# A change to a kernel

A Trainium2 kernel in raw Bass. Each change is traced through the code before it is run; then its result is given, and at the end why.

## The inputs

From the reference program:

~~~python
D_MODEL = 1024
BATCH = 1
SEQ = 256
DEPTH = 2
CONV_WIDTH = 512
CONV_HEADS = 8
CONV_HEAD_DIM = CONV_WIDTH // CONV_HEADS
CONV_K = 3
GMLP_WIDTH = 512
GMLP_HEADS = 4
GMLP_HEAD_DIM = GMLP_WIDTH // GMLP_HEADS
CHUNK = 128
MIX_WIDTH = CONV_WIDTH + GMLP_WIDTH
IN_PROJ_WIDTH = 3 * CONV_WIDTH + 2 * GMLP_WIDTH
D_FF_DENSE = 2816
N_EXPERTS = 8
TOP_K = 2
D_FF_EXPERT = 3584
N_DENSE = (DEPTH + 1) // 2
N_MOE = DEPTH // 2
ALPHA = (2 * DEPTH) ** 0.25
BETA = (8 * DEPTH) ** -0.25
LN_EPS = 1e-5
RMS_EPS = 1e-6
kernel_name = "hybrid_conv_sgu_moe_deepnorm"
_drawn_inputs = setup_inputs
def setup_inputs(seed: int = 0) -> dict:
    key = jax.random.key(seed)
    ks = jax.random.split(key, 24)
    n = jax.random.normal
    f32 = jnp.float32
    return {
        "x": n(ks[0], (BATCH, SEQ, D_MODEL), f32),
        "w_in": n(ks[1], (DEPTH, D_MODEL, IN_PROJ_WIDTH), f32) * D_MODEL ** -0.5,
        "conv_w": n(ks[2], (DEPTH, CONV_K, CONV_WIDTH), f32) * CONV_K ** -0.5,
        "v_g": 1.0 + 0.01 * n(ks[3], (DEPTH, GMLP_WIDTH), f32),
        "v_b": 0.01 * n(ks[4], (DEPTH, GMLP_WIDTH), f32),
        "w_s": n(ks[5], (DEPTH, GMLP_HEADS, CHUNK, CHUNK), f32) * CHUNK ** -0.5,
        "b_s": 1.0 + 0.01 * n(ks[6], (DEPTH, GMLP_HEADS, CHUNK), f32),
        "out_g": 1.0 + 0.01 * n(ks[7], (DEPTH, MIX_WIDTH), f32),
        "w_out": n(ks[8], (DEPTH, MIX_WIDTH, D_MODEL), f32) * (BETA * MIX_WIDTH ** -0.5),
        "ln1_g": 1.0 + 0.01 * n(ks[9], (DEPTH, D_MODEL), f32),
        "ln1_b": 0.01 * n(ks[10], (DEPTH, D_MODEL), f32),
        "ln2_g": 1.0 + 0.01 * n(ks[11], (DEPTH, D_MODEL), f32),
        "ln2_b": 0.01 * n(ks[12], (DEPTH, D_MODEL), f32),
        "w_gate": n(ks[13], (N_DENSE, D_MODEL, D_FF_DENSE), f32) * D_MODEL ** -0.5,
        "w_up": n(ks[14], (N_DENSE, D_MODEL, D_FF_DENSE), f32) * D_MODEL ** -0.5,
        "w_down": n(ks[15], (N_DENSE, D_FF_DENSE, D_MODEL), f32) * (BETA * D_FF_DENSE ** -0.5),
        "w_router": n(ks[16], (N_MOE, D_MODEL, N_EXPERTS), f32) * D_MODEL ** -0.5,
        "we_gate": n(ks[17], (N_MOE, N_EXPERTS, D_MODEL, D_FF_EXPERT), f32) * D_MODEL ** -0.5,
        "we_up": n(ks[18], (N_MOE, N_EXPERTS, D_MODEL, D_FF_EXPERT), f32) * D_MODEL ** -0.5,
        "we_down": n(ks[19], (N_MOE, N_EXPERTS, D_FF_EXPERT, D_MODEL), f32) * (BETA * D_FF_EXPERT ** -0.5),
    }
def setup_inputs(seed=0):
    import zlib
    import numpy as np
    out = dict(_drawn_inputs(seed))
    spreads = {}
    factors = {'v_g': 8.0,
     'v_b': 8.0,
     'b_s': 8.0,
     'out_g': 8.0,
     'ln1_g': 3.076,
     'ln1_b': 2.963,
     'ln2_g': 3.458,
     'ln2_b': 3.134}
    for name, (base, spread) in spreads.items():
        noise = np.random.default_rng([zlib.crc32(name.encode()), seed]).standard_normal(out[name].shape)
        drawn = base * np.exp(spread * noise) if base else spread * noise
        out[name] = __import__('jax').numpy.asarray(drawn.astype(out[name].dtype))
    for name, factor in factors.items():
        out[name] = (out[name] * factor).astype(out[name].dtype)
    return out
~~~

## The kernel

This version passes the check below. Parts that the changes do not touch are left out, as marked.

~~~python
import concourse.bass as bass
from concourse import mybir
from contextlib import ExitStack
P = 128
BANK = 512
DEPTH = 2
ALPHA = (2 * DEPTH) ** 0.25
LN_EPS = 1e-5
RMS_EPS = 1e-6
TINY = 2.0 ** -126
TOP_K = 2
def hybrid_trunk_kernel(nc, x_in, w_in, conv_w, v_g, v_b, w_s, b_s, out_g, w_out, ln1_g, ln1_b, ln2_g, ln2_b,
# ... lines 13 to 18 left out
    X = mybir.AxisListType.X
    ds = bass.ds
    _, TOK, D = x_in.shape
    NT = TOK // P
    KD = D // P
# ... lines 24 to 28 left out
    E = we_gate.shape[1]
# ... lines 30 to 34 left out
    PARTS = 4
# ... lines 36 to 49 left out
    OTHERS = E - 1
# ... lines 51 to 55 left out
    FIRST = ((0, 0, 2), (0, 2, 4), (0, 4, 6), (0, 6, 8), (1, 0, 4), (1, 4, 8))
    def dense_gate(j):
        return DENSE_AT + (3 * j - 1 if j else 0)
    def dense_up(j):
# ... lines 60 to 66 stand in the diff
    def light(i):
        return ORDER[i] == "L"
    def number(i):
        return ORDER[:i + 1].count(ORDER[i])
    def expert_step(i):
        return divmod(number(i) - 1, 2)
    def units(kind, k):
        return [i for i in range(N_UNITS) if ORDER[i] == kind and expert_step(i)[0] == k]
    def rank(kind, k):
        return k if kind == "L" else LIGHTS + k - 1
    def first_row(kind, k):
# ... lines 78 to 94 stand in the diff
        return sum(2 if FETCHED[f][0] == "H" else 1 for _, f in VISITS[:j])
    def heavy_chunks(j):
        return sum(2 for _, f in VISITS[:j] if FETCHED[f][0] == "H")
# ... lines 98 to 101 left out
    def kind_chunks(i):
        return sum(chunks(j) for j in range(i) if light(j) == light(i))
    def halves_before(i):
# ... lines 105 to 111 stand in the diff
        if visit_at(i) is None:
            order = order.replace("V", "")
        if visit_at(i) is None or FETCHED[VISITS[visit_at(i)][1]][0] == "L":
# ... lines 115 to 117 left out
    for unit in range(N_UNITS):
        rows_of_kind = {"g": iter(range(KD)), "u": iter(range(KD)), "d": iter(range(2 * KD))}
        for c in order_in(unit):
            if c in rows_of_kind:
                which, of = {"g": ("gate", unit), "u": ("up", unit), "d": ("down", unit - 1)}[c]
                PLACE[which, of, next(rows_of_kind[c])] = MOE_AT + len(PLACE)
    for pair in range(DOWNS[ORDER[-1]]):
        PLACE["down", N_UNITS - 1, pair] = MOE_AT + len(PLACE)
    MOE_PIECES = len(PLACE)
    IN_ORDER = sorted(PLACE, key=PLACE.get)
    assert MOE_PIECES == sum(2 * KD + DOWNS[kind] for kind in ORDER)
    def gate_piece(i, pair):
        return PLACE["gate", i, pair]
    def up_piece(i, pair):
        return PLACE["up", i, pair]
    def down_piece(i, pair):
        return PLACE["down", i, pair]
# ... lines 135 to 138 left out
    def last_down(i):
        return down_piece(i, DOWNS[ORDER[i]] - 1)
# ... lines 141 to 158 left out
    def slot_of(p):
# ... lines 160 to 174 left out
    with ctx:
        def sb(name, shape, dt=f32):
            return ctx.enter_context(nc.sbuf_tensor(name, shape, dt))
        def sem(name):
            return ctx.enter_context(nc.semaphore(name))
# ... lines 180 to 192 left out
        before = sb("before", [P, P], f32r)
# ... lines 194 to 198 left out
        slot_iota = sb("slot_iota", [P, TOK])
# ... lines 200 to 205 left out
        expert_of = numbers[:, 24:24 + OTHERS]
# ... lines 207 to 274 left out
        first_oh = small[:, 48:64].rearrange("p (n e) -> p n e", n=NT)
        second_oh = small[:, 64:80].rearrange("p (n e) -> p n e", n=NT)
        tmp_e = small[:, 80:96].rearrange("p (n e) -> p n e", n=NT)
        combine = small[:, 112:128].rearrange("p (n e) -> p n e", n=NT)
        place = small[:, 128:144]
        slot_of = small[:, 144:162].rearrange("p (n e) -> p n e", n=NT)
        gap = small[:, 170:172]
        exp_gap = small[:, 172:174]
        g_first = small[:, 174:176]
        g_second = small[:, 176:178]
        den = small[:, 178:180]
# ... lines 286 to 288 left out
        key = ranking[:, 0:E]
        ranks = ranking[:, 8:8 + OTHERS]
        below = ranking[:, 16:16 + OTHERS ** 2].rearrange("p (e f) -> p e f", e=OTHERS)
        at_rank = ranking[:, 72:72 + OTHERS ** 2].rearrange("p (q e) -> p q e", q=OTHERS)
        ranked = ranking[:, 128:128 + NT * OTHERS ** 2].rearrange("p (n q e) -> p n q e", n=NT, q=OTHERS)
        slot_at = ranking[:, 232:232 + NT * OTHERS].rearrange("p (n q) -> p n q", n=NT)
        expert_at = ranking[:, 248:248 + OTHERS]
# ... lines 296 to 309 left out
        accp = ctx.enter_context(nc.psum_tensor("accp", [P, 4, BANK], f32))
# ... lines 311 to 325 left out
        slot_filled = [sem(f"slot_filled{i}") for i in range(len(MOE_SLOTS))]
        rows_copied, h_turned = sem("rows_copied"), sem("h_turned")
        vrows_reloaded, ln_reloaded = sem("vrows_reloaded"), sem("ln_reloaded")
        hi_done, split_done, piece_used = sem("hi_done"), sem("split_done"), sem("piece_used")
        x_loaded = [[sem(f"x_loaded{n}{half}") for half in range(2)] for n in range(NT)]
        first_filled = [sem(f"first_filled{c}") for c in range(len(FIRST))]
        first_hi, first_split, v0_done = sem("first_hi"), sem("first_split"), sem("v0_done")
        ws_loaded, chan_loaded, vrows_loaded, bs_loaded, ln_loaded, wr_loaded = (
            sem(n) for n in ("ws_loaded", "chan_loaded", "vrows_loaded", "bs_loaded", "ln_loaded",
                             "wr_loaded"))
        ident_zero, ident_ready, consts_ready, before_ones, ws_masked, mean_conv_ready = (
            sem(n) for n in ("ident_zero", "ident_ready", "consts_ready", "before_ones", "ws_masked",
                             "mean_conv_ready"))
        x_transposed, ws_transposed, chan_transposed = sem("x_transposed"), sem("ws_transposed"), sem("chan_transposed")
        wsT_ready, chan_ready, xT_hi_ready, xT_ready = (
            sem(n) for n in ("wsT_ready", "chan_ready", "xT_hi_ready", "xT_ready"))
        z_done, v_gelu, v_var, v_rstd, v_ready, cg_ready, q_ready, zb_ready, y_conv_raw = (
            sem(n) for n in ("z_done", "v_gelu", "v_var", "v_rstd", "v_ready", "cg_ready", "q_ready", "zb_ready",
                             "y_conv_raw"))
        u_gelu, y_gmlp_raw, conv_square, conv_square_hi, conv_squared, gmlp_square, gmlp_square_hi, gmlp_squared = (
            sem(n) for n in ("u_gelu", "y_gmlp_raw", "conv_square", "conv_square_hi", "conv_squared", "gmlp_square",
                             "gmlp_square_hi", "gmlp_squared"))
        cg_copied, q_copied, q_summed, y_conv_copied, y_conv_summed = (
            sem(n) for n in ("cg_copied", "q_copied", "q_summed", "y_conv_copied", "y_conv_summed"))
        gate_copied, gate_summed, up_copied, up_summed = (
            sem(n) for n in ("gate_copied", "gate_summed", "up_copied", "up_summed"))
        conv_mean, gmlp_mean, rms_log, rms_ready, y_normed, y_hi_ready, y_ready = (
            sem(n) for n in ("conv_mean", "gmlp_mean", "rms_log", "rms_ready", "y_normed", "y_hi_ready", "y_ready"))
        sum_done, ln_var, ln_rstd, ln_norm = (sem(n) for n in ("sum_done", "ln_var", "ln_rstd", "ln_norm"))
        centred_ready, rows_copied_dve = sem("centred_ready"), sem("rows_copied_dve")
        router_consts, consts_rounded, bias_summed, bias_spread, bias_ready, pos_kept = (
            sem(n) for n in ("router_consts", "consts_rounded", "bias_summed", "bias_spread", "bias_ready", "pos_kept"))
        silu_ready, h_whole, h_hi_ready, h_ready = (sem(n) for n in ("silu_ready", "h_whole", "h_hi_ready", "h_ready"))
        logits_done, gap_ready, gap_exp, mask_ready, pos_done, pick_ready, x_hi_ready, x_lo_ready = (
            sem(n) for n in ("logits_done", "gap_ready", "gap_exp", "mask_ready", "pos_done", "pick_ready", "x_hi_ready", "x_lo_ready"))
        gathered, xg_hi_ready, xg_lo_ready, xg_turned, xg_rounded, xg_done = (
            sem(n) for n in ("gathered", "xg_hi_ready", "xg_lo_ready", "xg_turned", "xg_rounded", "xg_done"))
        tokens_written, tokens_summed, tokens_known, tokens_loaded = (
            sem(n) for n in ("tokens_written", "tokens_summed", "tokens_known", "tokens_loaded"))
        slots_written, slots_read = sem("slots_written"), sem("slots_read")
        e_silu, e_h, e_hT, e_hT_hi, e_hT_lo, ys_kept, ys_written, scattered, acc_added = (
# ... lines 367 to 373 stand in the diff
        over_silu, over_h, over_hT, over_hT_hi, over_hT_lo, over_rounded, over_ys, over_scattered, over_added = (
            sem(n) for n in ("over_silu", "over_h", "over_hT", "over_hT_hi", "over_hT_lo", "over_rounded", "over_ys",
                             "over_scattered", "over_added"))
        last_kept = sem("last_kept")
        row_mean, row_squares, out_scaled, out_ready = (
            sem(n) for n in ("row_mean", "row_squares", "out_scaled", "out_ready"))
        over_sums = sem("over_sums")
        out_written, dve_step = sem("out_written"), sem("dve_step")
# ... lines 382 to 419 left out
        def _(sp):
            def load(p, src):
                if EARLIER[p] is not None:
                    sp.wait_ge(*freed(EARLIER[p]))
                elif SLOTS[p] == RING:
                    sp.wait_ge(zb_ready, DEPTH)
                elif SLOTS[p] == RING + 1:
                    sp.wait_ge(ln_norm, transposed(2, 1, 1))
                sp.dma_start(raw_of(p).rearrange("p (k f) -> p k f", k=src.shape[1]), src).then_inc(
# ... lines 429 to 445 left out
            def small_inputs(i):
                if i == 2:
                    sp.dma_start(ws_raw, w_s.rearrange("l h t s -> t (l h) s")).then_inc(ws_loaded, 16)
                if i == 1:
                    for j, a in enumerate((v_g, v_b)):
                        sp.dma_start(v_rows[:, j, :], a[0].partition_broadcast(P)).then_inc(vrows_loaded, 16)
                if i == 3:
                    sp.dma_start(bs_rows[:], b_s.partition_broadcast(P)).then_inc(bs_loaded, 16)
                if i == 4:
                    for j, a in enumerate((ln1_g, ln1_b)):
                        sp.dma_start(ln_rows[:, j, :], a[0].partition_broadcast(P)).then_inc(ln_loaded, 16)
                    sp.dma_start(wr[:], w_router[0].rearrange("(k p) e -> p k e", p=P)).then_inc(wr_loaded, 16)
            def load_x(n):
                for half in range(2):
                    cols = slice(half * BANK, (half + 1) * BANK)
                    sp.dma_start(x[:, n, cols], x_in[0, n * P:(n + 1) * P, cols]).then_inc(x_loaded[n][half], 16)
            def load_first(p):
                src = columns(w_in[0], 3 * CW + GW + p * HALF)
                dst = raw[:, p, :].rearrange("p (k f) -> p k f", k=KD)
                for c, (piece, k0, k1) in enumerate(FIRST):
                    if piece == p:
                        sp.dma_start(dst[:, k0:k1, :], src[:, k0:k1, :]).then_inc(first_filled[c], 16)
# ... lines 468 to 472 left out
            for half in range(2):
                p = DENSE_AT + half
                sp.wait_ge(*split_of(p - RING))
                dst = raw[:, p % RING, :].rearrange("p (k i f) -> p k i f", k=KD // 2, i=2)
                for i, w in enumerate((w_gate, w_up)):
                    sp.dma_start(dst[:, :, i, :], half_rows(w[0], half, 0, HALF)).then_inc(slot_filled[p % RING], 16)
# ... lines 479 to 489 left out
                if (kind, k) == ("H", 0):
                    return w[0, 0, r0:r0 + n * P].rearrange("(p j) d -> p j d", j=n)
                return w[0, ds(ranked_expert[rank(kind, k)], 1), r0:r0 + n * P].rearrange("o (p j) d -> p (o j) d", j=n)
# ... lines 493 to 499 stand in the diff
                    if light(i):
                        r0, n = (FEW_BLOCKS * (2 * s + pair // 4) + 2 * (pair % 4)) * P, len(few_blocks(pair % 4))
                    else:
                        r0, n = (BLOCKS * s + 2 * pair) * P, 2
                    load(down_piece(i, pair), expert_part(we_down, ORDER[i], k, r0, n))
                else:
                    w = we_gate if which == "gate" else we_up
                    load(PLACE[which, i, pair],
                         expert_rows(w, ORDER[i], k)[:, pair:pair + 1, s * UNIT:(s + 1) * UNIT])
            for i, (n, cols) in enumerate(OUT_PARTS):
                sp.wait_ge(out_ready, i + 1)
                sp.dma_start(out[0, n * P:(n + 1) * P, cols], x[:, n, cols]).then_inc(out_written, 16)
            sp.wait_ge(out_written, 16 * len(OUT_PARTS))
        @block.gpsimd
        def _(pool):
# ... lines 515 to 566 left out
            def write_rows(j):
                kind, k = KEPT[j]
                r0 = first_row(kind, k)
                pool.wait_ge(ys_kept, j + 1)
                if kind == "L":
                    for rows, cols in zip(HALVES, LAST):
                        pool.dma_start(slot_rows[r0:r0 + FEW, cols], ys_rows[rows, 0:BANK]).then_inc(ys_written, 16)
                else:
                    pool.dma_start(slot_rows[r0:r0 + P, :], ys_rows[:]).then_inc(ys_written, 16)
            def fetch_tokens(f):
                pool.wait_ge(tokens_known, f // 2 + 1)
                if f == 0:
                    pool.wait_ge(tokens_written, 16 * NT)
                else:
                    pool.wait_ge(xg_turned, visit_chunks(visits_before(f)))
                count = FEW if FETCHED[f][0] == "L" else P
                nc.gpsimd.indirect_dma_start(more_rows[0:count, :], None, token_rows, bass.IndirectOffsetOnAxis(
                    ap=token_of[0:count, f:f + 1], axis=0)).then_inc(tokens_loaded, 16)
            for n in range(NT):
                pool.wait_ge(ln_norm, transposed(2, n, 1))
                pool.dma_start(token_rows[n * P:(n + 1) * P, :], x[:, n, :]).then_inc(tokens_written, 16)
# ... lines 588 to 595 stand in the diff
            for j in range(ALL_ROWS):
                if j >= TOP_K:
                    pool.wait_ge(piece_used, upto(last_up(units("H", 2)[-1])))
                nc.gpsimd.indirect_dma_start(rows_in[j], None, slot_rows, bass.IndirectOffsetOnAxis(
# ... lines 600 to 605 left out
        def _(act):
# ... lines 607 to 613 left out
            def split_hi(p):
# ... lines 615 to 617 left out
                if p >= PARTS:
                    act.wait_ge(piece_used, upto(SPLIT[SPLIT_NUMBER[p] - PARTS]))
# ... lines 620 to 623 left out
            def used(p):
                act.wait_ge(piece_used, upto(p))
# ... lines 626 to 777 left out
            nc.scalar.activation(exp_gap, gap, ACT.Exp).then_inc(gap_exp, 1)
# ... lines 779 to 783 left out
            def round_h(i, c):
# ... lines 785 to 787 left out
                if light(i):
                    nc.scalar.copy(hT_few[:, to], hT_bank[:, 0:len(blocks) * P]).then_inc(few_hT, 1)
                else:
                    nc.scalar.copy(hT_hi[:, to], hT_bank[:, 0:len(blocks) * P]).then_inc(e_hT_hi, 1)
            def keep_ys(j):
                kind, k = KEPT[j]
                used(last_down(units(kind, k)[-1]))
                if j:
                    act.wait_ge(ys_written, rows_written(j))
                if kind == "L":
                    nc.scalar.copy(ys_rows[:, 0:BANK], few_sum).then_inc(ys_kept, 1)
                else:
                    nc.scalar.copy(ys_rows[:], y_sum).then_inc(ys_kept, 1)
# ... lines 801 to 803 left out
            def round_tokens(j, c):
                _, f = VISITS[j]
# ... lines 806 to 817 left out
            split_next = [MOE_AT + PARTS]
            def splits_to(p):
                while split_next[0] <= min(p, MOE_AT + MOE_PIECES - 1):
                    split_hi(split_next[0])
                    split_next[0] += 1
            for i in range(N_UNITS):
                if kept_in(i - 1) is not None:
                    keep_ys(kept_in(i - 1))
                p, turned = gate_piece(i, 0) - 1, 0
                for c in order_in(i):
# ... lines 828 to 833 stand in the diff
                                scale_tokens(i - 1)
                    elif c == "T":
                        round_h(i - 1, turned)
                        turned += 1
                    elif c in "VW":
                        round_tokens(visit_at(i), "VW".index(c))
                    elif c == "K":
                        copy_pick()
            for c in range(chunks(N_UNITS - 1)):
                round_h(N_UNITS - 1, c)
            def keep_last():
                used(MOE_AT + MOE_PIECES - 1)
                act.wait_ge(acc_added, added(ALL_ROWS))
                nc.scalar.copy(last_rows_in, few_sum).then_inc(last_kept, 1)
            def finish_variances():
                used(MOE_AT + MOE_PIECES - 1)
                for n in range(NT):
                    row_variance(3, n, raw[:, 0, 0:D])
            def overflow(e):
# ... lines 853 to 857 left out
                def round_piece(j):
                    act.wait_ge(over_loaded, e * (16 * E_PIECES) + 16 * (j + 1))
                    if j >= PARTS:
                        act.wait_ge(over_used, over_piece(e, j - PARTS))
                    nc.scalar.copy(w_hi[:, j % PARTS, :], raw[:, j % 2, :]).then_inc(over_hi, 1)
# ... lines 863 to 902 left out
        def _(dve):
            steps = [0]
            def step(ins):
                steps[0] += 1
                ins.then_inc(dve_step, 1)
                dve.wait_ge(dve_step, steps[0])
# ... lines 909 to 919 left out
            def used(p):
                dve.wait_ge(piece_used, upto(p))
# ... lines 922 to 937 left out
            def negative_mean(n):
                nc.vector.tensor_scalar(neg_mean[:, n:n + 1], row_sums[:, 2 * n:2 * n + 1],
                                        row_sums[:, 2 * n + 1:2 * n + 2], -1.0 / D, ALU.add, ALU.mult).then_inc(row_mean, 1)
# ... lines 941 to 951 left out
            def centre(number, n):
                dve.wait_ge(row_mean, NT * number + n + 1)
                for half in range(2):
                    cols = slice(half * BANK, (half + 1) * BANK)
                    nc.vector.scalar_tensor_tensor(out=centred[:, n, cols], in0=x[:, n, cols],
                                                   scalar=neg_mean[:, n:n + 1], in1=ln_rows[:, 0, cols],
                                                   op0=ALU.add, op1=ALU.mult).then_inc(centred_ready, 1)
            def layer_norm(number, last_piece):
                def scale(n):
                    dve.wait_ge(ln_rstd, NT * number + n + 1)
                    for half in range(2):
                        dve.wait_ge(centred_ready, 2 * (NT * number + n) + half + 1)
                        cols = slice(half * BANK, (half + 1) * BANK)
                        nc.vector.scalar_tensor_tensor(out=x[:, n, cols], in0=centred[:, n, cols],
                                                       scalar=rstd[:, 2 + n:3 + n], in1=ln_rows[:, 1, cols],
                                                       op0=ALU.mult, op1=ALU.add).then_inc(ln_norm, 1)
# ... lines 968 to 984 left out
            def finish_tile(n):
                dve.wait_ge(centred_ready, 2 * (NT * 2 + n) + 2)
                dve.wait_ge(ln_rstd, NT * 2 + n + 1)
                nc.vector.scalar_tensor_tensor(out=x[:, n, :], in0=centred[:, n, :], scalar=rstd[:, 2 + n:3 + n],
                                               in1=ln_rows[:, 1, :], op0=ALU.mult, op1=ALU.add).then_inc(ln_norm, 2)
            def choose(j):
                for c, ek in enumerate(FETCHED[2 * j:2 * j + 2]):
                    for n in range(NT):
                        if ek == LAST_ONE:
                            to = pick[:, n, c, :].rearrange("p (i t) -> p i t", i=2)
                            places = slot_iota[:, 0:FEW].unsqueeze(1).to_broadcast([P, 2, FEW])
                        else:
                            to, places = pick[:, n, c, :], slot_iota[:, 0:P]
                        last = nc.vector.tensor_scalar(to, places, slot_at[:, n, rank(*ek):rank(*ek) + 1], None,
                                                       ALU.is_equal)
                last.then_inc(pick_ready, 1)
# ... lines 1001 to 1019 left out
            for l in range(DEPTH):
# ... lines 1021 to 1023 left out
                for n in range(NT):
# ... lines 1025 to 1031 left out
                    nc.vector.tensor_tensor(v[:, n, :], v[:, n, :], v_rows[:, 1, :], ALU.add).then_inc(v_ready, 1)
                    dve.wait_ge(cg_copied, 2 * l + n + 1)
                    nc.vector.tensor_tensor(cg[:, 2 * n:2 * n + 2, :], turn[:, 2 * n:2 * n + 2, 0:HALF],
                                            cg[:, 2 * n:2 * n + 2, :], ALU.add).then_inc(cg_ready, 1)
# ... lines 1036 to 1041 left out
                for i in range(2):
                    split_lo(at + 6 + i)
                    dve.wait_ge(q_copied, 2 * l + i + 1)
                    nc.vector.tensor_tensor(q[:, 2 * i:2 * i + 2, 2:], turn[:, 2 * i:2 * i + 2, 0:HALF],
                                            q[:, 2 * i:2 * i + 2, 2:], ALU.add).then_inc(q_summed, 1)
# ... lines 1047 to 1064 left out
                nc.vector.tensor_tensor(y[:, 0:2, :], turn[:, 0:2, 0:HALF], y[:, 0:2, :], ALU.add).then_inc(
# ... lines 1066 to 1122 left out
                else:
# ... lines 1124 to 1133 left out
                    nc.vector.tensor_reduce(bias_part, bias_terms.rearrange("p k e -> p e k"), X,
                                            ALU.add).then_inc(bias_summed, 1)
                    for j in range(GROUPS):
                        p = DENSE_AT + 3 * j + 3
                        if j:
                            dve.wait_ge(gate_copied, j)
                            nc.vector.tensor_tensor(silu_buf[:, j % 2], turn[:, 0:2, 0:HALF], gate_rest,
                                                    ALU.add).then_inc(gate_summed, 1)
# ... lines 1142 to 1147 left out
                        elif j < GROUPS - 1:
                            dve.wait_ge(up_copied, j)
                            nc.vector.tensor_tensor(h_buf[:, j % 2], turn[:, 2:4, 0:HALF], up_rest,
                                                    ALU.add).then_inc(up_summed, 1)
# ... lines 1152 to 1155 left out
                        else:
                            dve.wait_ge(silu_ready, j + 1)
                            used(dense_up(j))
# ... lines 1159 to 1180 left out
            negative_mean(1)
            centre(2, 1)
            dve.wait_ge(x_transposed, transposed(3, 1, 0))
# ... lines 1184 to 1189 stand in the diff
            def bcast(a):
                return a.unsqueeze(2).to_broadcast([P, NT, E])
            for n in range(NT):
                dve.wait_ge(logits_done, n + 1)
                last = nc.vector.scalar_tensor_tensor(out=logits[:, n, :], in0=accp[:, n, 0:E],
                                                      scalar=rstd[:, 2 + n:3 + n], in1=router_bias,
                                                      op0=ALU.mult, op1=ALU.add)
            step(last)
            others = logits.unsqueeze(2).to_broadcast([P, NT, E, E])
            own = logits.unsqueeze(3).to_broadcast([P, NT, E, E])
            step(nc.vector.tensor_tensor(versus, others, own, ALU.subtract))
            step(nc.vector.tensor_tensor(versus, versus, margin[:].unsqueeze(1).to_broadcast([P, NT, E, E]), ALU.is_ge))
            step(nc.vector.tensor_reduce(place, versus.rearrange("p n e f -> p (n e) f"), X, ALU.add))
            placed = place.rearrange("p (n e) -> p n e", n=NT)
            nc.vector.tensor_scalar(mask[:], placed, 2.5, None, ALU.is_lt).then_inc(mask_ready, 1)
            nc.vector.tensor_scalar(first_oh, placed, 1.0, None, ALU.is_equal)
            step(nc.vector.tensor_scalar(second_oh, placed, 2.0, None, ALU.is_equal))
            dve.wait_ge(pos_done, 1)
# ... lines 1208 to 1210 left out
            for n in range(NT):
                nc.vector.tensor_scalar(pick[:, n, 0, :], slot_iota[:, 0:P], pos[:, n, 0:1], chosen[:, n, 0:1],
                                        ALU.is_equal, ALU.mult).then_inc(pick_ready, 1)
            nc.vector.scalar_tensor_tensor(out=slot_of[:, :, 0:E], in0=pos, scalar=1000.0, in1=chosen, op0=ALU.add,
# ... lines 1215 to 1219 left out
            step(nc.vector.tensor_scalar_add(slot_of[:, :, 0:E], slot_of[:, :, 0:E], -1000.0))
            for b in range(2):
                dve.wait_ge(gathered, 2 + b + 1)
                nc.vector.tensor_copy(xg_lo[0][:, 4 * b:4 * b + 4, :],
                                      first_lo_slots[:, 4 * b:4 * b + 4, :]).then_inc(xg_lo_ready, 1)
# ... lines 1225 to 1238 stand in the diff
                    dve.wait_ge(e_silu, halves_before(i) + half + 1)
                    up = half_banks[1 if light(i) else half]
                    nc.vector.tensor_tensor(parts(silu_e[:, half, :]), up, parts(silu_e[:, half, :]),
                                            ALU.mult).then_inc(e_h, 1)
            def rest_of_h(i, c):
                if light(i):
                    return
                blocks = turned_blocks(i, c)
# ... lines 1247 to 1275 stand in the diff
                nc.vector.tensor_scalar(is_light[:, 1:E], ranks, LIGHTS - 0.5, None, ALU.is_lt)
                nc.vector.tensor_scalar(not_last[:, 1:E], ranks, float(rank(*LAST_ONE)), None, ALU.not_equal)
                step(nc.vector.tensor_scalar(block_at[:, 1:E], ranks, float(P // FEW), (1.0 - LIGHTS) * (P // FEW),
                                             ALU.mult, ALU.add))
                step(nc.vector.scalar_tensor_tensor(out=light_less, in0=is_light, scalar=FEW / P - 1.0, in1=block_at,
                                                    op0=ALU.mult, op1=ALU.mult))
                nc.vector.scalar_tensor_tensor(out=wide_slot, in0=over_tokens(is_light), scalar=float(FEW),
                                               in1=slot_of[:, :, 0:E], op0=ALU.mult, op1=ALU.add)
                nc.vector.scalar_tensor_tensor(out=wide_count, in0=is_light, scalar=float(FEW), in1=key,
                                               op0=ALU.mult, op1=ALU.add)
                step(nc.vector.scalar_tensor_tensor(out=block_at, in0=is_light,
                                                    scalar=float(HEAVIES * P // FEW + LIGHTS - 1),
                                                    in1=block_at, op0=ALU.mult, op1=ALU.add))
                step(nc.vector.tensor_tensor(block_at, block_at, light_less, ALU.add))
                step(nc.vector.scalar_tensor_tensor(out=wide_count, in0=slot_iota[:, 0:E], scalar=-1.0 / 16,
                                                    in1=wide_count, op0=ALU.mult, op1=ALU.add))
                step(nc.vector.tensor_reduce(most, wide_count, X, ALU.max))
                nc.vector.tensor_copy(most_i, most[0:1, :])
                nc.vector.scalar_tensor_tensor(out=usable_tmp, in0=wide_slot, scalar=P - 0.5, in1=over_tokens(not_last),
                                               op0=ALU.is_lt, op1=ALU.mult)
                step(nc.vector.scalar_tensor_tensor(out=usable_rows, in0=over_tokens(block_at), scalar=float(FEW),
                                                    in1=slot_of[:, :, 0:E], op0=ALU.mult, op1=ALU.add))
                nc.vector.tensor_tensor(usable_rows, usable_rows, usable_tmp, ALU.mult)
                nc.vector.tensor_tensor(usable_gates, combine, usable_tmp, ALU.mult)
# ... lines 1300 to 1303 left out
                step(nc.vector.tensor_reduce(combine_last, ranked[:, 0, 0:NT, :], X, ALU.add))
            def rows_and_weights(k):
                chosen_k = (first_oh, second_oh)[k]
                for source, to in ((usable_rows, row_of), (usable_gates, weight_of)):
                    step(nc.vector.tensor_tensor(usable_tmp, source, chosen_k, ALU.mult))
                    step(nc.vector.tensor_reduce(to.rearrange("p (n k) -> p n k", k=TOP_K)[:, :, k], usable_tmp, X,
                                                 ALU.add))
            def rest_of_tokens(j, c):
                _, f = VISITS[j]
# ... lines 1313 to 1318 left out
            def know_tokens(j):
                n = len(FETCHED[2 * j:2 * j + 2])
                dve.wait_ge(tokens_summed, j + 1)
                nc.vector.tensor_copy(token_of[:, 2 * j:2 * j + n],
                                      sums_bank[:, 0:2 * n:2]).then_inc(tokens_known, 1)
            def add_rows(j):
                n, _ = ROWS[j]
                dve.wait_ge(acc_added, added(j))
# ... lines 1327 to 1341 stand in the diff
                while split_next[0] <= min(p, MOE_AT + MOE_PIECES - 1):
                    split_lo(split_next[0])
                    split_next[0] += 1
            for i in range(N_UNITS):
                p, turned = gate_piece(i, 0) - 1, 0
                for c in order_in(i):
                    if c in "gud":
                        p += 1
# ... lines 1350 to 1367 stand in the diff
                add_rows(j)
            def finish_experts(means):
                dve.wait_ge(acc_added, added(ALL_ROWS))
                for n in range(NT):
                    for c, cols in enumerate(LAST):
                        dve.wait_ge(scattered, 2 * n + c + 1)
                        nc.vector.scalar_tensor_tensor(out=x[:, n, cols], in0=last_bank(n, cols),
                                                       scalar=combine_last[:, n:n + 1], in1=x[:, n, cols], op0=ALU.mult,
                                                       op1=ALU.add, accum_out=row_sums[:, 2 * n + c:2 * n + c + 1]
# ... lines 1377 to 1380 left out
            def finish_rows():
                dve.wait_ge(ln_reloaded, 32 * 3)
                dve.wait_ge(e_hT, chunks_before(N_UNITS))
                for n in range(NT):
                    dve.wait_ge(row_mean, NT * 3 + n + 1)
                    nc.vector.scalar_tensor_tensor(out=centred[:, n, :], in0=x[:, n, :], scalar=neg_mean[:, n:n + 1],
                                                   in1=ln_rows[:, 0, :], op0=ALU.add, op1=ALU.mult).then_inc(out_scaled, 1)
                for n, cols in OUT_PARTS:
                    dve.wait_ge(out_scaled, n + 1)
                    dve.wait_ge(ln_rstd, NT * 3 + n + 1)
                    nc.vector.scalar_tensor_tensor(out=x[:, n, cols], in0=centred[:, n, cols],
                                                   scalar=rstd[:, 2 + n:3 + n], in1=ln_rows[:, 1, cols],
                                                   op0=ALU.mult, op1=ALU.add).then_inc(out_ready, 1)
            def overflow(e):
# ... lines 1395 to 1398 left out
                def rest_of_piece(j):
                    dve.wait_ge(over_hi, over_piece(e, j))
                    rest_of(w_lo[:, j % PARTS, :], raw[:, j % 2, :], w_hi[:, j % PARTS, :]).then_inc(over_split, 1)
# ... lines 1402 to 1413 left out
                for j, (n, half) in enumerate(SCATTER):
                    cols = slice(half * BANK, (half + 1) * BANK)
                    dve.wait_ge(over_scattered, e * 4 + (j + 1))
                    nc.vector.scalar_tensor_tensor(out=x[:, n, cols], in0=turn[:, j, :],
                                                   scalar=combine[:, n, ds(e, 1)], in1=x[:, n, cols], op0=ALU.mult,
                                                   op1=ALU.add).then_inc(over_added, 1)
# ... lines 1420 to 1429 left out
            with dve.Else():
# ... lines 1431 to 1435 left out
                for n in range(NT):
                    for c in range(2):
                        nc.vector.tensor_reduce(row_sums[:, 2 * n + c:2 * n + c + 1],
                                                x[:, n, c * BANK:(c + 1) * BANK], X, ALU.add).then_inc(over_sums, 1)
# ... lines 1440 to 1443 left out
        def _(pe):
# ... lines 1445 to 1710 left out
            nc.tensor.matmul(accp[:, 2, E:2 * E], ones[:], mask[:, 0, :], start=False, stop=True).then_inc(pos_done, 1)
            nc.tensor.matmul(accp[:, 3, 0:E], ones[:], mask[:, 0, :], start=True, stop=False)
            nc.tensor.matmul(accp[:, 3, 0:E], ones[:], mask[:, 1, :], start=False, stop=True).then_inc(pos_done, 1)
# ... lines 1714 to 1734 left out
            def turn_left(i):
                pe.wait_ge(few_hT if light(i) else e_hT_lo, kind_chunks(i) + chunks(i))
            def bank_left(i):
                if visit_at(i) is not None:
                    pe.wait_ge(xg_done, visit_chunks(visit_at(i) + 1))
                elif i in SUM_AT:
                    pe.wait_ge(tokens_known, SUM_AT.index(i) + 1)
# ... lines 1742 to 1745 left out
            def turn_h(i, c):
# ... lines 1747 to 1750 left out
                else:
                    pe.wait_ge(e_h, halves_before(i + 1))
                    pe.wait_ge(few_hT if light(i) else e_hT_lo, kind_chunks(i) + c)
# ... lines 1754 to 1847 left out
            def down(i, pair):
                kind, (e, s) = ORDER[i], expert_step(i)
                if light(i):
                    pe.wait_ge(few_hT, kind_chunks(i) + few_blocks(pair % 4)[-1] // TURNED + 1)
                else:
                    pe.wait_ge(e_hT_lo, kind_chunks(i) + pair // 2 + 1)
                if pair == 0 and s == 0 and e:
                    pe.wait_ge(ys_kept, KEPT.index((kind, e - 1)) + 1)
# ... lines 1856 to 1873 left out
            def turn_tokens(j, c):
                i, f = VISITS[j]
                if c:
# ... lines 1877 to 1883 stand in the diff
                        pe.wait_ge(slots_read, 1)
                count, part = (FEW, range(KD)) if FETCHED[f][0] == "L" else (P, range(4 * c, 4 * c + 4))
                for at, k in enumerate(part):
# ... lines 1887 to 1889 left out
            def first_gate():
                ws = [wide_columns([a[:, part_of(MOE_AT + k), :] for a in (w_hi, w_lo)]) for k in range(PARTS)]
                for k in range(PARTS):
# ... lines 1893 to 1898 left out
                for k in range(PARTS):
# ... lines 1900 to 1927 left out
            for i in range(N_UNITS):
# ... lines 1929 to 1931 left out
                elif visit_at(i - 1) is not None:
                    pe.wait_ge(xg_done, visit_chunks(visit_at(i - 1) + 1))
                for c in order_in(i):
                    if c == "g":
                        if i or gates >= PARTS:
# ... lines 1937 to 1942 left out
                        down(i - 1, downs)
                        downs += 1
                    elif c == "T":
# ... lines 1946 to 1952 stand in the diff
                    elif c == "K":
                        turn_left(i - 1)
                        transpose_pick(picks_bank, 0).then_inc(slots_written, 1)
            for c in range(chunks(N_UNITS - 1)):
                turn_h(N_UNITS - 1, c)
            for pair in range(DOWNS[ORDER[-1]]):
                down(N_UNITS - 1, pair)
            last_scatter()
            def overflow(e):
# ... lines 1962 to 1966 left out
                for s in range(STEPS):
                    for j in range(4):
                        pe.wait_ge(over_split, over_piece(e, 6 * s + j))
                        half_step(turn[:, j // 2, :], j % 2, (xg_hi[0], xg_lo[0]),
                                  [a[:, (6 * s + j) % PARTS, :] for a in (w_hi, w_lo)]).then_inc(over_used, 1)
# ... lines 1972 to 1974 left out
                    for half in range(2):
                        pe.wait_ge(over_split, over_piece(e, 6 * s + 4 + half))
                        part = (6 * s + 4 + half) % PARTS
# ... lines 1978 to 2006 left out
~~~

## The check

Each version is built for the chip and then run in the instruction-level simulator with its race detector on. The run must end, and the outputs must be finite and agree with the reference within bounds. A version can fail by a data race, a semaphore race, a deadlock, NaN or inf, wrong values, a read of memory that it has not written, or a refusal by the build. The simulator fills memory that was never written with NaN and refuses most reads of bytes that still belong to an earlier tile.

## Change 1, to the kernel above

~~~diff
--- before.py
+++ after.py
@@ -60,7 +60,7 @@
         return dense_gate(j) + 1
     def dense_down(j):
         return dense_gate(j + 1) + 2 if j < GROUPS - 1 else MIX1_AT - 1
-    ORDER = "HH" + "LH" * 6 + "LL"
+    ORDER = "HL" * E
     N_UNITS = len(ORDER)
     DOWNS = {"H": 7, "L": 8}
     assert ORDER.count("H") == HEAVIES * 2 and ORDER.count("L") == LIGHTS * 2
@@ -78,17 +78,16 @@
         return k * P if kind == "H" else HEAVIES * P + k * FEW
     LAST_ONE = ("L", LIGHTS - 1)
     FETCHED = (("L", 0), ("H", 1), ("L", 1), ("H", 2), ("L", 2), ("H", 3), LAST_ONE)
-    VISITS = ((1, 0), (2, 1), (4, 2), (6, 3), (8, 4), (10, 5), (12, 6))
+    VISITS = ((0, 0), (1, 1), (3, 2), (5, 3), (7, 4), (9, 5), (11, 6))
     KEPT = [ek for k in range(4) for ek in (("H", k), ("L", k)) if ek != LAST_ONE]
-    SUM_AT = (1, 2, 3, 4)
-    PICK_AT = 5
-    RANK_AT = 2
+    SUM_AT = (0, 1, 2, 3)
+    PICK_AT = 4
     def visit_at(i):
         return next((j for j, v in enumerate(VISITS) if v[0] == i), None)
     def visits_before(f):
         return next(j for j, v in enumerate(VISITS) if v[1] == f)
-    def fetch_at(i):
-        return next((f for f in range(OTHERS) if i == (VISITS[visits_before(f) - 1][0] if f else 0)), None)
+    def fetch_behind(i):
+        return next((f for f in range(1, OTHERS) if i == VISITS[visits_before(f) - 1][0]), None)
     def kept_in(i):
         return next((j for j, ek in enumerate(KEPT) if units(*ek)[-1] == i - 1), None)
     def visit_chunks(j):
@@ -105,7 +104,9 @@
         return sum(1 if light(j) else 2 for j in range(i))
     def order_in(i):
         if i == 0:
-            return "g" * KD + "u" * KD
+            return "ggggggSgg" + "uuuuuuVuu"
+        if i == N_UNITS - 1:
+            return "gTgTgTdgTdgdgdgdgdd" + "uuuuuuuu"
         order = ("gTgTdggdggSdggd" if light(i - 1) else "gTgTgTdgTggSdggd") + "uudVuudWuuduud"
         if i not in SUM_AT:
             order = order.replace("S", "K" if i == PICK_AT else "")
@@ -367,7 +368,7 @@
             sem(n) for n in ("e_silu", "e_h", "e_hT", "e_hT_hi", "e_hT_lo", "ys_kept", "ys_written", "scattered",
                              "acc_added"))
         rows_chosen, rows_loaded = sem("rows_chosen"), [sem(f"rows_loaded{j}") for j in range(NT * TOP_K)]
-        few_hT = sem("few_hT")
+        few_hT, experts_known = sem("few_hT"), sem("experts_known")
         over_loaded, over_hi, over_split, over_used, over_pick, over_gathered, over_xg = (
             sem(n) for n in ("over_loaded", "over_hi", "over_split", "over_used", "over_pick", "over_gathered",
                              "over_xg"))
@@ -493,7 +494,7 @@
             for which, i, pair in IN_ORDER:
                 k, s = expert_step(i)
                 if (which, i, pair) == ("gate", ORDER.index("L"), 0):
-                    sp.wait_ge(tokens_known, 1)
+                    sp.wait_ge(experts_known, 1)
                     ranked_expert = [sp.value_load(expert_of[0:1, q:q + 1], min_val=1, max_val=E - 1)
                                      for q in range(OTHERS)]
                 if which == "down":
@@ -588,8 +589,11 @@
             for i in range(N_UNITS):
                 if kept_in(i - 1) is not None:
                     write_rows(kept_in(i - 1))
-                if fetch_at(i) is not None:
-                    fetch_tokens(fetch_at(i))
+                if i == 0:
+                    fetch_tokens(0)
+                if fetch_behind(i) is not None:
+                    fetch_tokens(fetch_behind(i))
+            write_rows(kept_in(N_UNITS - 1))
             pool.wait_ge(ys_written, rows_written(len(KEPT)))
             pool.wait_ge(rows_chosen, 1)
             pool.wait_ge(xg_turned, visit_chunks(len(VISITS)))
@@ -828,6 +832,8 @@
                     if c in "gud":
                         p += 1
                         splits_to(p + (1 if light(i) else 2))
+                        if i == N_UNITS - 1 and p == last_down(i - 1):
+                            keep_ys(kept_in(i))
                         if p == last_gate(i):
                             leave_gate(i)
                             if i in (1, 2):
@@ -1184,6 +1190,29 @@
             nc.vector.tensor_copy(xT[:, 0:4, P:2 * P],
                                   turn[:, 2, :].rearrange("p (k t) -> p k t", t=P)).then_inc(rows_copied_dve, 1)
             finish_tile(1)
+            def over_tokens(a):
+                return a.unsqueeze(1).to_broadcast([P, NT, E])
+            def rank_experts():
+                dve.wait_ge(pos_done, 2)
+                step(nc.vector.scalar_tensor_tensor(out=key, in0=slot_iota[:, 0:E], scalar=1.0 / 16, in1=accp[:, 3, 0:E],
+                                                    op0=ALU.mult, op1=ALU.add))
+                keys = key[:, 1:E]
+                step(nc.vector.tensor_tensor(below, keys.unsqueeze(1).to_broadcast([P, OTHERS, OTHERS]),
+                                             keys.unsqueeze(2).to_broadcast([P, OTHERS, OTHERS]), ALU.is_lt))
+                step(nc.vector.tensor_reduce(ranks, below, X, ALU.add))
+                ordinals = slot_iota[:, 0:OTHERS]
+                step(nc.vector.tensor_tensor(at_rank, ranks.unsqueeze(1).to_broadcast([P, OTHERS, OTHERS]),
+                                             ordinals.unsqueeze(2).to_broadcast([P, OTHERS, OTHERS]), ALU.is_equal))
+                for n in range(NT):
+                    last = nc.vector.tensor_tensor(ranked[:, n], at_rank, slot_of[:, n, 1:E].unsqueeze(1).to_broadcast(
+                        [P, OTHERS, OTHERS]), ALU.mult)
+                step(last)
+                step(nc.vector.tensor_reduce(slot_at, ranked, X, ALU.add))
+                choose(0)
+                step(nc.vector.tensor_tensor(below, at_rank, slot_iota[:, 1:E].unsqueeze(1).to_broadcast(
+                    [P, OTHERS, OTHERS]), ALU.mult))
+                step(nc.vector.tensor_reduce(expert_at, below, X, ALU.add))
+                nc.vector.tensor_copy(expert_of, expert_at).then_inc(experts_known, 1)
             def low_rows(n, cols):
                 dve.wait_ge(x_hi_ready, n + 1)
                 rest_of(x_lo[:, n, cols], x[:, n, cols], x_hi[:, n, cols]).then_inc(x_lo_ready, 1)
@@ -1225,14 +1254,8 @@
             step(nc.vector.tensor_tensor(tmp_e, second_oh, first_oh, ALU.subtract))
             step(nc.vector.tensor_tensor(tmp_e, tmp_e, logits, ALU.mult))
             nc.vector.tensor_reduce(gap, tmp_e, X, ALU.add).then_inc(gap_ready, 1)
+            rank_experts()
             splits(MOE_AT + 2, MOE_AT + 3)
-            dve.wait_ge(gap_exp, 1)
-            step(nc.vector.tensor_scalar_add(den, exp_gap, 1.0))
-            step(nc.vector.reciprocal(g_first, den))
-            step(nc.vector.tensor_tensor(g_second, exp_gap, g_first, ALU.mult))
-            nc.vector.tensor_tensor(combine, first_oh, bcast(g_first), ALU.mult)
-            step(nc.vector.tensor_tensor(tmp_e, second_oh, bcast(g_second), ALU.mult))
-            step(nc.vector.tensor_tensor(combine, combine, tmp_e, ALU.add))
             def times_up(i):
                 used(last_up(i))
                 for half in range(1 if light(i) else 2):
@@ -1247,29 +1270,14 @@
                 to = slice(blocks.start * P, blocks.stop * P)
                 dve.wait_ge(e_hT_hi, kind_chunks(i) + c + 1)
                 rest_of(hT_lo[:, to], hT_bank[:, 0:len(blocks) * P], hT_hi[:, to]).then_inc(e_hT_lo, 1)
-            def over_tokens(a):
-                return a.unsqueeze(1).to_broadcast([P, NT, E])
-            def rank_experts():
-                dve.wait_ge(pos_done, 2)
-                step(nc.vector.scalar_tensor_tensor(out=key, in0=slot_iota[:, 0:E], scalar=1.0 / 16, in1=accp[:, 3, 0:E],
-                                                    op0=ALU.mult, op1=ALU.add))
-                keys = key[:, 1:E]
-                step(nc.vector.tensor_tensor(below, keys.unsqueeze(1).to_broadcast([P, OTHERS, OTHERS]),
-                                             keys.unsqueeze(2).to_broadcast([P, OTHERS, OTHERS]), ALU.is_lt))
-                step(nc.vector.tensor_reduce(ranks, below, X, ALU.add))
-                ordinals = slot_iota[:, 0:OTHERS]
-                step(nc.vector.tensor_tensor(at_rank, ranks.unsqueeze(1).to_broadcast([P, OTHERS, OTHERS]),
-                                             ordinals.unsqueeze(2).to_broadcast([P, OTHERS, OTHERS]), ALU.is_equal))
-                for n in range(NT):
-                    last = nc.vector.tensor_tensor(ranked[:, n], at_rank, slot_of[:, n, 1:E].unsqueeze(1).to_broadcast(
-                        [P, OTHERS, OTHERS]), ALU.mult)
-                step(last)
-                step(nc.vector.tensor_reduce(slot_at, ranked, X, ALU.add))
-                choose(0)
-                step(nc.vector.tensor_tensor(below, at_rank, slot_iota[:, 1:E].unsqueeze(1).to_broadcast(
-                    [P, OTHERS, OTHERS]), ALU.mult))
-                step(nc.vector.tensor_reduce(expert_at, below, X, ALU.add))
-                nc.vector.tensor_copy(expert_of, expert_at)
+            def combine_gates():
+                dve.wait_ge(gap_exp, 1)
+                step(nc.vector.tensor_scalar_add(den, exp_gap, 1.0))
+                step(nc.vector.reciprocal(g_first, den))
+                step(nc.vector.tensor_tensor(g_second, exp_gap, g_first, ALU.mult))
+                nc.vector.tensor_tensor(combine, first_oh, bcast(g_first), ALU.mult)
+                step(nc.vector.tensor_tensor(tmp_e, second_oh, bcast(g_second), ALU.mult))
+                step(nc.vector.tensor_tensor(combine, combine, tmp_e, ALU.add))
             def usable_choices():
                 for a, first in ((is_light, 0.0), (block_at, 0.0), (not_last, 1.0)):
                     nc.vector.memset(a[:, 0:1], first)
@@ -1327,15 +1335,13 @@
                 dve.wait_ge(rows_loaded[j], 16)
                 nc.vector.scalar_tensor_tensor(out=x[:, n, :], in0=rows_in[j], scalar=weight_of[:, j:j + 1],
                                                in1=x[:, n, :], op0=ALU.mult, op1=ALU.add).then_inc(acc_added, 1)
-            def after_up(i):
-                if i in SUM_AT:
-                    if SUM_AT.index(i) + 1 < len(SUM_AT):
-                        choose(SUM_AT.index(i) + 1)
-                if i == 2:
+            def amid_up(i):
+                if i == 1:
+                    combine_gates()
                     usable_choices()
-                if i in (4, 6):
-                    rows_and_weights(i // 2 - 2)
-                if i == 6:
+                if i in (3, 5):
+                    rows_and_weights(i // 2 - 1)
+                if i == 5:
                     nc.vector.tensor_copy(rows_of, row_of).then_inc(rows_chosen, 1)
             split_next = [MOE_AT + PARTS]
             def splits_to(p):
@@ -1350,18 +1356,17 @@
                         if p == last_up(i):
                             splits_to(p + (0 if light(i) else 2))
                             times_up(i)
-                            after_up(i)
                         else:
                             splits_to(p + (1 if light(i) else 2))
-                        if i == 0 and p == up_piece(0, RANK_AT):
-                            splits_to(p + PARTS)
-                            used(p)
-                            rank_experts()
+                        if i and p == down_piece(i - 1, 4):
+                            amid_up(i)
                     elif c == "T":
                         rest_of_h(i - 1, turned)
                         turned += 1
                     elif c == "S":
                         know_tokens(SUM_AT.index(i))
+                        if SUM_AT.index(i) + 1 < len(SUM_AT):
+                            choose(SUM_AT.index(i) + 1)
                     elif c in "VW":
                         rest_of_tokens(visit_at(i), "VW".index(c))
             for j in range(ALL_ROWS):
@@ -1877,7 +1882,8 @@
                     pe.wait_ge(xg_done, visit_chunks(j) + 1)
                 else:
                     pe.wait_ge(tokens_loaded, 16 * (f + 1))
-                    turn_left(i - 1)
+                    if i:
+                        turn_left(i - 1)
                     if i in SUM_AT:
                         pe.wait_ge(tokens_known, SUM_AT.index(i) + 1)
                     if i == PICK_AT:
@@ -1946,7 +1952,8 @@
                         turn_h(i - 1, turned)
                         turned += 1
                     elif c == "S":
-                        turn_left(i - 1)
+                        if i:
+                            turn_left(i - 1)
                         sum_tokens(SUM_AT.index(i))
                     elif c in "VW":
                         turn_tokens(visit_at(i), "VW".index(c))
~~~

### Trace

**Step 1. The diff, hunk by hunk.**
- `ORDER` becomes `"HL" * E`: unit numbering, piece places, waits by unit.
- `VISITS`, `SUM_AT`, `PICK_AT` move one unit earlier; `RANK_AT` goes; `fetch_at` becomes `fetch_behind`.
- `order_in` gets special strings for units 0 and 15.
- New semaphore `experts_known`; SP waits on it before `value_load`.
- Pool: `fetch_tokens(0)` at unit 0 beside `fetch_behind`, and a trailing `write_rows`.
- ACT: `keep_ys` inside the last unit.
- DVE: `rank_experts` moves before the units (`accp[:, 3]`, `ranking`, `pick`, `expert_of`); `combine_gates` moves into unit 1; `after_up` becomes `amid_up`; `choose` follows `know_tokens`.
- PE: `turn_left` is guarded by `if i:` in V and S.

**Step 2. Order strings.** E = 8, so units run H0s0, L0s0, H0s1, L0s1, H1s0, up to H3s1 (14), L3s1 (15). There are eight of each kind, as the assert needs.
- Unit 0: 6+2 g and 6+2 u.
- Odd middle unit, after a heavy: `gTgTgTdgTggSdggd` has 8 g, 4 T, 3 d; `uudVuudWuuduud` adds 8 u, 4 d. Seven downs, as `DOWNS["H"]`.
- Even unit, after a light: 8 g, 2 T, 4 d, plus 4 d. Eight.
- Unit 15: `gTgTgTdgTdgdgdgdgdd` has 8 g, 4 T, 7 d, then 8 u.

The piece assert holds. Unit 0's string is returned before filtering, but unit 0 is in `SUM_AT` and has a one-chunk light visit, so S and V without W are right. In unit 15 pair 0 needs chunk 1 and three T have run; pair 6 needs chunk 4, and the fourth T precedes the second d.

**Step 3. Visits against first use.** f=0 (L0) is visited in unit 0 and used in 1. f=1 (H1): visit 1, use 4. f=2 (L1): visit 3, use 5. f=3: 5, 8. f=6: 11, 13. At unit i the PE has `pe.wait_ge(xg_done, visit_chunks(visit_at(i - 1) + 1))`; unit 2 therefore waits for H1's chunks, before unit 4 reads them. L0's wait is at unit 1.

**Step 4. Is H1 rounded over H0's tokens?** H0 is still read in unit 2 while H1's visit is in unit 1; formerly H0 had ended. The buffer choice in `round_tokens` is left out. Two printed facts bear on it. `xg_hi[0]` and `xg_lo[0]` are members of lists. The Pool's rows wait `upto(last_up(units("H", 2)[-1]))` names the end of H2, although H3 is already loaded by then and still to be used; that fits heavy experts alternating between two buffers. Under alternation H2 enters at unit 5 after H0 ended at 2, and H3 at 9 after H1 ended at 6. Lights overlapped before in the same way: L1 was visited in L0's last unit, as it is now. No fault follows from printed lines; this remains the main uncertainty.

**Step 5. Early `rank_experts`.** It reads `accp[:, 3, 0:E]` after `dve.wait_ge(pos_done, 2)`, and the second increment is on the last matmul of that group. The old read was later, in unit 0's ups, so those values lasted until then. Does `choose(0)` overwrite `pick` while the first gather reads it? Two DVE waits, `gathered` 3 and 4, stand before the call and cover the low-part gathers, the last ones; matmuls complete in program order by the Trainium skill's TensorE page. Closed. `slot_of` ended in a `step`; each reduce is stepped; `below` is rewritten only after its reader completed. `expert_at` is stepped before the copy with `experts_known`.

**Step 6. SP.** The first light gate is `("gate", 1, 0)`; only H0 pieces precede it, and `expert_part` returns for H0 without `ranked_expert`. The wait needs only DVE work before the units, which depends on earlier loads. No cycle. `expert_of` and `token_of` are named separately, and `experts_known` is incremented once.

**Step 7. Sums and picks.** S in unit 0: what held the shared bank earlier? Unit 0's gates need `xg_hi[0]` and `xg_lo[0]`, so the gather banks have been drained; the sum needs picks, made after the `accp` read. `know_tokens(0)` waits `tokens_summed` 1, then `choose(1)` rewrites `pick`: PE has finished. `choose(3)` runs at unit 2's S, sum 3 in unit 3, and K in unit 4 transposes index 0, LAST_ONE's pick. V in unit 0 waits `tokens_known` 1 before reusing the bank; there is no unit -1, so skipping `turn_left` is proper. Unit 1's turns follow `bank_left`, whose visit branch waits for `xg_done`. The exact call in `turn_h` is left out.

**Step 8. Pool.** i=0: f=0 waits `tokens_known` 1; then f=1, since `VISITS[0][0]` is 0, waits `xg_turned` 1 and `tokens_known` 1. i=1: f=2, known 2, `xg_turned` 3. i=9: f=6, known 4. All fetches are issued before their visiting unit needs them. Writes: j=0 at i=4, 1 at 5, 2 at 8, 3 at 9, 4 at 12, 5 at 13, and j=6 after the loop (`kept_in(15)`: last unit 14). Each of j=0 to 5 waits for an ACT copy at the start of the same unit, which depends on downs of the unit before. At i=9 the write wants `ys_kept` 4, and unit 9's own visit data was fetched at i=7. No circle.

**Step 9. ACT's last copy.** At `p == last_down(14)` ACT has split up to p, and `leave_gate` came at the earlier last g. `keep_ys(6)` waits `used(last_down(14))` and `rows_written(6)`; writes 0 to 5 are issued by Pool i=13. DVE's splits do not wait on this copy. H downs of expert e wait `ys_kept` for e-1: unit 12's downs, in 13, need 5, given at unit 12; unit 13's, in 14, need 6, given at 13.

**Step 10. Gates and choices.** `down_piece(i - 1, 4)` is the second d of the up phase in units 1, 3 and 5, so `amid_up` fires once each. Unit 1 runs `combine_gates` then `usable_choices`; units 3 and 5 give `rows_and_weights` 0 and 1, then `rows_chosen`. Before `tmp_e` is rewritten, `gap_exp` 1 implies the gap reduction finished. `combine` has no printed reader before `usable_choices`. `ranked` is reused for `combine_last` after `slot_at` was reduced; `slot_at` sits in separate columns 232 to 245.

**Step 11. Neighbours and names.** `over_tokens`, `bcast`, `choose` and `combine_gates` are defined before their calls. Operands are those of the moved instructions, with the same engine and memories. Removing `used(p)` drops only a wait whose duties `pos_done` and `gathered` take over.

**Step 12. Weighing.** No printed line yields a cycle, stale read or miscount. The riskiest new access is the early write of `pick` by `choose(0)`, closed by `dve.wait_ge(gathered, 2 + b + 1)`; the unseen heavy buffer choice in step 4 keeps some doubt, as a race or wrong values. The forecast is a pass.

Verdict before the run: it passes the check (chance of passing: 80 in 100).

### Result

The version passed the check. It also gave the right result on a Trainium2 chip.

## Why change 1 passed

A near version deadlocked:

~~~text
DeadlockException: Deadlock detected!
simulate(): machine quiescent with 18 timeline(s) still parked — deadlock:
  core 0 I-1856: parked on SemWait { wait: SyncWait { sync_type: semaphore, id: 207, ant_name: Some("xg_turned"), wait_mode: sem_ge_imm, wait_value: Some(3), wait_reg: None }, receive_overhead_ns: 8 }
  core 0 I-2456: parked on SemWait { wait: SyncWait { sync_type: semaphore, id: 207, ant_name: Some("xg_turned"), wait_mode: sem_ge_imm, wait_value: Some(2), wait_reg: None }, receive_overhead_ns: 8 }
[cut]
~~~

From that version to this one:

~~~diff
--- before.py
+++ after.py
@@ -87,6 +87,6 @@
     def visits_before(f):
         return next(j for j, v in enumerate(VISITS) if v[1] == f)
-    def fetch_at(i):
-        return next((f for f in range(OTHERS) if i == (VISITS[visits_before(f) - 1][0] if f else 0)), None)
+    def fetch_behind(i):
+        return next((f for f in range(1, OTHERS) if i == VISITS[visits_before(f) - 1][0]), None)
     def kept_in(i):
         return next((j for j, ek in enumerate(KEPT) if units(*ek)[-1] == i - 1), None)
@@ -590,6 +590,8 @@
                 if kept_in(i - 1) is not None:
                     write_rows(kept_in(i - 1))
-                if fetch_at(i) is not None:
-                    fetch_tokens(fetch_at(i))
+                if i == 0:
+                    fetch_tokens(0)
+                if fetch_behind(i) is not None:
+                    fetch_tokens(fetch_behind(i))
             write_rows(kept_in(N_UNITS - 1))
             pool.wait_ge(ys_written, rows_written(len(KEPT)))
~~~

The weakest place is the Pool's fetch schedule. Moving `VISITS` to start at `(0, 0)` makes two fetches due at unit 0: f=0, the special case, and f=1, whose preceding visit is `VISITS[0][0]` = 0. This version issues both: `if i == 0: fetch_tokens(0)`, then `fetch_tokens(fetch_behind(i))` with `fetch_behind` over `range(1, OTHERS)`. Each visit's `pe.wait_ge(tokens_loaded, 16 * (f + 1))` can then be met.

The near version used `fetch_at`, whose `next(...)` returns one f per unit. At i=0 it returned 0, so f=1 was never fetched. By the code, the visit of f=1 waits for `tokens_loaded` 32 and only f=0's 16 arrive. `xg_turned` stays at 1, from L0's single chunk. At i=1 the Pool's fetch of f=2 waits for `visit_chunks(2)` = 1 + 2 = 3. The message shows exactly a wait on `xg_turned` for 3 (I-1856, likely that fetch) and one for 2 (I-2456, likely the rounding of f=1's first chunk, whose wait is left out). The old order had no such clash: f=0 was due at 0 and f=1 at `VISITS[0][0]` = 1.

The deciding rule comes from the code: one fetch per f, and the semaphore counts them in order.

The trace in hindsight. The forecast was right. Step 8 decided it: it walked i=0 through f=0 and then f=1, and continued to f=2 waiting for `xg_turned` 3, which is the wait the near version never met. Step 12 ranks the early write of `pick` as riskiest, but the near run points to the fetches. Step 9 is loose once: unit 13, which it lists under "H downs", is light (the printed wait goes by `kind`).

Step 4 guessed that heavy experts alternate between two buffers; the lines are left out, and the passing run settles only that no race or wrong value appeared. Step 7 left the exact wait in `turn_h` unseen. Step 6 cites `expert_part`, while the gate and up pieces before the wait go through `expert_rows`, whose body is left out; the run ended, so that order held.

To carry over. When a schedule table moves so that two events fall on the same step, check whether a lookup built on `next(...)` returns only one of them, and count the fetches issued against the semaphore values that the consumers wait for.
